# A change to a kernel

A Trainium2 kernel in Tile. Each change is traced through the code before it is run; then its result is given, and at the end why.

## The inputs

From the reference program:

~~~python
D_MODEL = 2048
BATCH = 1
SEQ = 256
DEPTH = 1
MLA_HEADS = 8
QK_NOPE = 128
QK_ROPE = 64
V_HEAD = 128
Q_LORA = 512
KV_LORA = 512
ROPE_THETA = 10000.0
Q_BLOCK = 128
GDN_HEADS = 8
GDN_DK = 128
GDN_DV = 128
CONV_WIDTH = 4
CHUNK = 64
GDN_QK = GDN_HEADS * GDN_DK
GDN_V = GDN_HEADS * GDN_DV
CONV_CH = 2 * GDN_QK + GDN_V
D_FF = ((8 * D_MODEL // 3 + 255) // 256) * 256
EPS = 1e-6
IN_SIZES = (Q_LORA, KV_LORA, QK_ROPE, GDN_QK, GDN_QK, GDN_V, GDN_V, GDN_HEADS, GDN_HEADS, 2 * D_MODEL)
IN_WIDTH = Q_LORA + KV_LORA + QK_ROPE + 2 * GDN_QK + 2 * GDN_V + 2 * GDN_HEADS + 2 * D_MODEL
N_MIXERS = 3
EXPAND = 2
D_INNER = EXPAND * D_MODEL
CHUNK_2 = 128
A_GROUPS = 8
A_GROUP_DIM = D_INNER // A_GROUPS
B_GROUPS = 8
B_GROUP_DIM = D_INNER // B_GROUPS
POOL_WINDOWS = (2, 4, 8, 16)
C_GROUPS = len(POOL_WINDOWS)
C_GROUP_DIM = D_INNER // C_GROUPS
_drawn_inputs = setup_inputs
def setup_inputs(seed=0):
    out = dict(first_inputs(seed))
    for name, value in second_inputs(seed + 1).items():
        if name != "x":
            out[name + "_2"] = value
    return out
def setup_inputs(seed=0):
    import zlib
    import numpy as np
    out = dict(_drawn_inputs(seed))
    spreads = {}
    factors = {'b_ada': 5.264,
     'norm_mix': 8.0,
     'norm_ffn': 8.0,
     'q_a_norm': 8.0,
     'kv_a_norm': 8.0,
     'gdn_norm': 8.0,
     'a_v_gain_2': 6.228}
    for name, (base, spread) in spreads.items():
        noise = np.random.default_rng([zlib.crc32(name.encode()), seed]).standard_normal(out[name].shape)
        drawn = base * np.exp(spread * noise) if base else spread * noise
        out[name] = jnp.asarray(drawn.astype(out[name].dtype))
    for name, factor in factors.items():
        out[name] = (out[name] * factor).astype(out[name].dtype)
    return out
~~~

## The kernel

This version passes the check below. Parts that the changes do not touch are left out, as marked.

~~~python
import math
from collections import deque
from contextlib import ExitStack
import numpy as np
import concourse.bass as bass
import concourse.tile as tile
from concourse import mybir
from concourse._compat import with_exitstack
F32 = mybir.dt.float32
F32R = mybir.dt.float32r
I32 = mybir.dt.int32
AF = mybir.ActivationFunctionType
ALU = mybir.AluOpType
AX = mybir.AxisListType
PSUM = bass.MemoryType.PSUM
P = 128
T = 256
NT = T // P
D = 2048
KD = D // P
DFF = 5632
DIN = 4096
H = 8
EPS = 1e-6
NB = 512
NW = 64
NW2 = 5
BACKLOG = 2.5
C_C, C_NMIX, C_NFFN, C_QN, C_KVN, C_CONV, C_BS = 0, 16, 32, 48, 52, 56, 152
N_COLS = 160
K_ID, K_ONES, K_U, K_STRICT, K_AMASK, K_LEV, K_ROPE = 0, 128, 256, 384, 512, 896, 896 + 2 * 128
N_CONST = K_ROPE + 128
# ... lines 33 to 53 left out
def two_pi_parts():
    rest, parts = 2.0 * math.pi, []
    for _ in range(3):
        e = math.floor(math.log2(rest)) - 11
        part = math.floor(rest / 2.0 ** e) * 2.0 ** e
        parts.append(part)
        rest -= part
    return parts
class Pace:
    PER = {"PE": 0.0, "ACT": 0.00083, "DVE": 0.00105}
    def __init__(self):
        self.t = {"PE": 0.0, "ACT": 0.0, "DVE": 0.0, "POOL": 0.0, "SP": 0.0, "DMA": 0.0}
        self.written, self.read, self.alias = {}, {}, {}
        self.end = 0.0
    def key(self, ap):
        n = ap.tensor.name
        return self.alias.get(n, n)
    def op(self, eng, cost, reads, writes, after=0.0):
        start = self.t[eng]
        r, w = [self.key(a) for a in reads], [self.key(a) for a in writes]
        for k in r + w:
            end, by = self.written.get(k, (0.0, eng))
            if by != eng:
                start = max(start, end)
        for k in w:
            for by, end in self.read.get(k, {}).items():
                if by != eng:
                    start = max(start, end)
        end = start + cost
        self.t[eng] = end
        end += after
        for k in r:
            self.read.setdefault(k, {})[eng] = end
        for k in w:
            self.written[k] = end, eng
            self.read[k] = {}
        self.end = max(self.end, end)
        return end
class Paced:
    def __init__(self, engine, name, pace):
        self.engine, self.name, self.pace = engine, name, pace
    def __getattr__(self, what):
        fn = getattr(self.engine, what)
        def call(*args, **kw):
            aps = [a for a in list(args) + list(kw.values()) if hasattr(a, "tensor")]
            out = kw.get("out", aps[0])
            writes = [out] + ([kw["accum_out"]] if kw.get("accum_out") is not None else [])
            reads = [a for a in aps if all(a is not w for w in writes)]
            n = 1
            for d in out.shape[1:]:
                n *= d
            if what == "dma_start":
                nbytes = n * out.shape[0] * 4
                start = self.pace.t[self.name]
                self.pace.t["DMA"] = max(self.pace.t["DMA"], start)
                self.pace.op("DMA", max(nbytes / 360e3, 0.06), reads, writes, 2.0)
            elif self.name == "PE":
                if what == "transpose":
                    cost = 0.12
                elif aps[1].dtype == F32R:
                    cost = 0.0035 + n / 2400.0
                else:
                    cost = max(0.11, 0.03 + 4 * n / 2400.0)
                self.pace.op("PE", cost, reads, writes, 0.1)
            elif self.name == "POOL":
                self.pace.op("POOL", 0.5, reads, writes)
            elif self.name == "ACT":
                cost = 0.16 + 0.00066 * n + (0.1 if kw.get("accum_out") is not None else 0.0)
                self.pace.op("ACT", cost, reads, writes, 0.1)
            else:
                if what == "tensor_reduce":
                    n = 1
                    for d in kw["in_"].shape[1:]:
                        n *= d
                cost = 0.06 + 0.00105 * n
                if any(hasattr(kw.get(s), "tensor") for s in ("scalar", "scalar1", "scalar2")):
                    cost += 0.06
                elif what in ("tensor_scalar", "tensor_copy") and n > 64:
                    cost = 0.06 + 0.00053 * n
                self.pace.op("DVE", cost, reads, writes, 0.1)
            return fn(*args, **kw)
        return call
@with_exitstack
def block_kernel(ctx, tc, A):
    nc = tc.nc
    pace = Pace()
    pe, act, dve = Paced(nc.tensor, "PE", pace), Paced(nc.scalar, "ACT", pace), Paced(nc.vector, "DVE", pace)
    pool, sync = Paced(nc.gpsimd, "POOL", pace), Paced(nc.sync, "SP", pace)
    ctx.enter_context(tc.manual_schedule())
    cp = ctx.enter_context(tc.tile_pool(name="cp", bufs=1))
    sp = ctx.enter_context(tc.tile_pool(name="sp", bufs=1))
    wk = ctx.enter_context(tc.tile_pool(name="wk", bufs=1))
    first_phase = ExitStack()
    p1 = first_phase.enter_context(tc.tile_pool(name="p1", bufs=1))
    ps_g = ctx.enter_context(tc.tile_pool(name="ps_g", bufs=4, space=PSUM))
    ps_m = ctx.enter_context(tc.tile_pool(name="ps_m", bufs=4, space=PSUM))
    dr = ctx.enter_context(tc.tile_pool(name="dr", bufs=1, space=bass.MemoryType.DRAM))
    count = [0]
    second = []
    def name(s):
        count[0] += 1
        return f"{s}_{count[0]}"
    def wt(shape=(P, NB), dt=F32, s="w"):
        return wk.tile(list(shape), dt, tag="w", bufs=NW, name=name(s))
    def wt2(shape=(P, NB), dt=F32, s="w"):
        return second[0].tile(list(shape), dt, tag="w2", bufs=NW2, name=name(s))
    def small(n, s="s"):
        return cp.tile([P, n], F32, tag=f"small{n}", bufs=3 if n >= 64 else 10, name=name(s))
    def keep(shape, s, dt=F32):
        return cp.tile(list(shape), dt, tag=s, bufs=1, name=s)
    def bc(ap, n):
        return ap.unsqueeze(len(ap.shape)).broadcast_to(list(ap.shape) + [n])
    def mid(ap, n):
        return ap.unsqueeze(1).broadcast_to([ap.shape[0], n, ap.shape[1]])
    now = [0.0]
    banks_free = [0.0] * 4
    def mbank(shape=(P, NB)):
        assert banks_free
        banks_free.remove(min(banks_free))
        return ps_m.tile(list(shape), F32, tag="m", name=name("m"))
    def full(n=1):
        return sum(b <= now[0] for b in banks_free) < n
    def done(n=1):
        for _ in range(n):
            banks_free.append(pace.end)
    cols = keep([P, N_COLS], "cols")
    act.dma_start(out=cols, in_=A["cols"])
    con = keep([P, N_CONST], "con")
    act.dma_start(out=con, in_=A["const"])
    ident = con[:, K_ID:K_ID + P]
    ones = con[:, K_ONES:K_ONES + P]
    umask = con[:, K_U:K_U + P]
    strict = con[:, K_STRICT:K_STRICT + P]
    def rsqrt(m, n, s="rs", iters=3):
        t = cp.tile([P, n], I32, tag=f"rsi{n}", bufs=3, name=name("rsi"))
        y = small(n, s)
        a = small(n, "rsa")
        dve.tensor_scalar(out=t, in0=m.bitcast(I32), scalar1=1, scalar2=None, op0=ALU.logical_shift_right)
        dve.tensor_scalar(out=y.bitcast(I32), in0=t, scalar1=-1, scalar2=0x5F3759DF, op0=ALU.mult, op1=ALU.add)
        for _ in range(iters):
            dve.scalar_tensor_tensor(out=a, in0=y, scalar=-0.5, in1=y, op0=ALU.mult, op1=ALU.mult)
            dve.tensor_tensor(out=a, in0=a, in1=m, op=ALU.mult)
            dve.scalar_tensor_tensor(out=y, in0=a, scalar=1.5, in1=y, op0=ALU.add, op1=ALU.mult)
        return y
    def tanh_half(x, out):
        act.activation(out=out, in_=x, func=AF.Tanh, scale=0.5)
    def copy(out, x):
        act.activation(out=out, in_=x, func=AF.Copy)
    def split(src, s, alloc=None):
        alloc = alloc or wt
        h, l = alloc((P, 4, P), F32R, s + "h"), alloc((P, 4, P), F32R, s + "l")
        copy(h, src)
        dve.tensor_tensor(out=l, in0=src, in1=h.bitcast(F32), op=ALU.subtract)
        return h, l
    def tpose4(nat, n=4):
        b = mbank((P, 4, P))
        for k in range(n):
            pe.transpose(b[:, k, :], nat[:, k * P:(k + 1) * P] if len(nat.shape) == 2 else nat[:, k, :], ident)
        return b
    stream = deque()
    loaded = deque()
    ready = deque()
    RAW, AHEAD = 6, 4
    rings = {}
    def ring(x, s, n):
        rings[s] = rings.get(s, -1) + 1
        pace.alias[x.tensor.name] = f"{s}{rings[s] % n}"
    def load():
        while stream and len(loaded) < RAW:
            src, width, fn = stream.popleft()
            if src is None:
                loaded.append((None, fn))
                continue
            raw = sp.tile([P, 2, width], F32, tag="raw", bufs=RAW, name=name("raw"))
            ring(raw, "raw", RAW)
            sync.dma_start(out=raw, in_=src)
            loaded.append((raw, fn))
    def process():
        load()
        while loaded:
            raw, fn = loaded.popleft()
            if fn is not None:
                pace.end = 0.0
                fn(raw)
                load()
                continue
            h = sp.tile(list(raw.shape), F32R, tag="wh", bufs=AHEAD, name=name("wh"))
            l = sp.tile(list(raw.shape), F32R, tag="wl", bufs=AHEAD, name=name("wl"))
            ring(h, "wh", AHEAD)
            ring(l, "wl", AHEAD)
            copy(h, raw)
            dve.tensor_tensor(out=l, in0=raw, in1=h.bitcast(F32), op=ALU.subtract)
            ready.append((h, l))
            load()
            return
    late = []
    active = []
    ready_at = {}
    def spawn(g, first=False):
        ready_at[id(g)] = pace.end
        active.insert(0 if first else len(active), g)
    def spawn_first(g):
        spawn(g, True)
    def chains(force=False):
        if force:
            events = list(ready_at.values()) + banks_free + [pace.t["DVE"] - BACKLOG]
            events = [e for e in events if e > now[0]]
            now[0] = max(pace.t["PE"], min(events) if events else now[0])
        else:
            now[0] = pace.t["PE"]
        ran = True
        while ran:
            ran = False
            for g in list(active):
                if ready_at.get(id(g), 0.0) > now[0] or pace.t["DVE"] > now[0] + BACKLOG:
                    continue
                pace.end = 0.0
                r = next(g, "done")
                if r == "done":
                    active.remove(g)
                    del ready_at[id(g)]
                elif r != "wait":
                    ready_at[id(g)] = pace.end
                    ran = True
    def tick(mm):
        while len(ready) < AHEAD and (stream or loaded):
            process()
        now_, late[:] = late[:], []
        h, l = ready.popleft()
        mm(h, l, 0)
        for f in now_:
            pace.end = 0.0
            f()
        chains()
        mm(h, l, 1)
        chains()
    def idle():
        now_, late[:] = late[:], []
        for f in now_:
            pace.end = 0.0
            f()
        chains(True)
    def until(cond):
        n = 0
        while not cond():
            idle()
            n += 1
            assert n < 4000
    def settle():
        until(lambda: not late and not active)
    def gemm(units, stat, then, width=NB, u0=0):
        banks = [ps_g.tile([P, width], F32, tag="g", name=name("g")) for _ in range(NT)]
        for b in banks:
            ring(b, "g", 4)
        for u in range(units):
            for i in range(0, 4, 2):
                until(lambda: stat[u0 + u] is not None and None not in stat[u0 + u])
                def mm(h, l, k):
                    for t in range(NT):
                        xh, xl = stat[u0 + u][t]
                        first, last = u == 0 and i + k == 0, u == units - 1 and i + k == 3
                        pe.matmul(banks[t], xh[:, i + k, :], h[:, k, :], start=first, stop=False)
                        pe.matmul(banks[t], xh[:, i + k, :], l[:, k, :], start=False, stop=False)
                        pe.matmul(banks[t], xl[:, i + k, :], h[:, k, :], start=False, stop=last)
                tick(mm)
        late.append(lambda: then(banks))
    def to_stat(dst, t, nat, s, alloc=None):
        while full():
            yield "wait"
        b = tpose4(nat)
        yield 0.0
        dst[t] = split(b, s, alloc)
        done()
        yield 0.6
    w_m = A["w_in_m"]
    NFIRST = 12
    def first_src(b, u):
        return (A["w_in_s"] if b == "s" else w_m[b])[u]
    def weights(src):
        return [(src[u, i], src.shape[4], None) for u in range(src.shape[0]) for i in range(2)]
    acc = {}
    def ada_tile(n, late_):
        return wt((P, n), s="acc") if late_ else p1.tile([P, n], F32, tag="acc", bufs=2, name=name("acc"))
    def ada_start(a, row):
        pool.memset(a, 0.0)
        sync.dma_start(out=a[0:1], in_=row)
    def ada_add(a, raw, k):
        dve.scalar_tensor_tensor(out=a, in0=raw, scalar=cact[:, k:k + 1], in1=a, op0=ALU.mult, op1=ALU.add)
    def ada_first(u):
        def begin(_):
            a = ada_tile(2 * NB, False)
            acc["first", u] = a.rearrange("p (i n) -> p i n", i=2)
            ada_start(acc["first", u], A["b_ada"][0:2, u * NB:(u + 1) * NB].unsqueeze(0))
        def step(k):
            def fn(raw):
                ada_add(acc["first", u].rearrange("p i n -> p (i n)"), raw.rearrange("p i n -> p (i n)"), k)
            return fn
        def end(_):
            spawn(first_h(u))
        return ([(None, 0, begin)] + [(A["w_ada1"][u, k], NB, step(k)) for k in range(KD)]
                + ([(None, 0, end)] if u else []))
    def ada(chunk, late_, after):
        n = NB if late_ else 2 * NB
        def begin(_):
            while chunk in (4, 2) and {4: 3, 2: 4}[chunk] not in rows:
                chains(True)
            a = [ada_tile(n, late_) for _ in range(D // n)]
            acc[chunk, "t"] = a
            for j in range(D // n):
                ada_start(a[j], A["b_ada"][chunk:chunk + 1, j * n:(j + 1) * n])
            acc[chunk] = [a[j * NB // n][:, j * NB % n:j * NB % n + NB] for j in range(4)]
        def step(j, k):
            def fn(raw):
                if late_:
                    for i in range(2):
                        ada_add(acc[chunk][2 * j + i], raw[:, i, :], k)
                else:
                    ada_add(acc[chunk, "t"][j], raw.rearrange("p a b -> p (a b)"), k)
            return fn
        return ([(None, 0, begin)]
                + [(A["w_ada"][chunk - 2, j, k].rearrange("p (a b) -> p a b", a=2), NB, step(j, k))
                   for j in range(2) for k in range(KD)]
                + [(None, 0, lambda _: spawn_first(after(chunk)))])
    rows = {}
    def mod_rows(scale):
        def go(chunk):
            out = []
            for j in range(4):
                while full():
                    yield "wait"
                b = mbank()
                pe.matmul(b, ones, acc[chunk][j], start=True, stop=True)
                yield 0.0
                r = wt(s="modrow")
                act.activation(out=r, in_=b, func=AF.Copy, scale=scale)
                done()
                out.append(r)
                yield 0.0
            rows[chunk] = out
        return go
    def mod_cols(chunk):
        while full():
            yield "wait"
        b = mbank((P, KD))
        for k in range(KD):
            pe.matmul(b[:, k:k + 1], acc[chunk][k // 4][:, (k % 4) * P:(k % 4 + 1) * P], ones[:, 0:1],
                      start=True, stop=True)
        yield 0.0
        o = keep([P, KD], f"mod{chunk}")
        dve.tensor_copy(o, b)
        done()
        yield 0.1
        rows[chunk] = o
    def merge(main, side, upto):
        out, n = [], 0
        for i, e in enumerate(main):
            out.append(e)
            m = min(len(side), -(-(i + 1) * len(side) // upto))
            out += side[n:m]
            n = m
        return out + side[n:]
    first_blocks = ["s"] + list(range(NFIRST))
    FIRST_ORDER = ["s", 0, 1, 2, 3, 4, ("q", 0), 5, ("q", 1), 6, ("kv", 0), 7, ("kv", 2), 8, 9, 10, 11]
    SECOND_ORDER = [12, 13, ("q", 2), ("kv", 1), ("kv", 3), 14, 15, 16, 17]
    stream.extend(ada_first(0))
    for u in range(3):
        m = [e for b in first_blocks for e in weights(first_src(b, slice(u, u + 1)))]
        stream.extend(merge(m, ada_first(u + 1), 2 * NFIRST - 5))
    m = []
    for b in FIRST_ORDER:
        if isinstance(b, tuple):
            m += weights(A["w_u" + b[0]][b[1]])
        else:
            m += weights(first_src(b, slice(3, 4)))
    for b in SECOND_ORDER:
        m += weights(A["w_u" + b[0]][b[1]] if isinstance(b, tuple) else w_m[b])
    for j in range(4):
        m += weights(A["w_o_mla"][j])
    m += [e for j in range(4) for e in weights(A["w_o_gdn"][j])]
    m_o = [e for j in range(4) for e in weights(A["w_o"][j])]
    stream.extend(merge(m, ada(3, False, mod_cols) + ada(4, False, mod_cols) + ada(2, False, mod_rows(0.5)),
                        len(m) - 4))
    stream.extend(m_o)
    stream.extend(merge([e for j in range(2 * DFF // NB) for e in weights(A["w_gate_up"][j])],
                        ada(5, True, mod_rows(1.0)), 160))
    for j in range(4):
        stream.extend(weights(A["w_down"][j]))
    for j in range(24):
        stream.extend(weights(A["a_w_in"][j]))
    for j in range(4):
        stream.extend(weights(A["a_w_out"][j]))
    cact = keep([P, KD], "cact")
    tanh_half(cols[:, C_C:C_C + KD], cact)
    dve.tensor_scalar(out=cact, in0=cact, scalar1=0.5, scalar2=0.5, op0=ALU.mult, op1=ALU.add)
    dve.tensor_tensor(out=cact, in0=cact, in1=cols[:, C_C:C_C + KD], op=ALU.mult)
    xT = []
    for u in range(4):
        row = []
        for t in range(NT):
            x_ = wt((P, 4, P), s="xT")
            act.dma_start(out=x_, in_=A["xT"][:, u, t])
            row.append(x_)
        xT.append(row)
    pos = keep([P, NT], "pos", I32)
    act.dma_start(out=pos, in_=A["positions"])
    gnorm = keep([P, P], "gnorm")
    act.dma_start(out=gnorm, in_=A["gdn_norm"].broadcast_to([P, P]))
    headv = keep([P, 16], "headv")
    act.dma_start(out=headv, in_=A["headv"].broadcast_to([P, 16]))
    ssb = mbank((P, NT, P))
    for t in range(NT):
        for u in range(4):
            sq = wt((P, 4, P), s="sq")
            act.activation(out=sq, in_=xT[u][t], func=AF.Square)
            for k in range(4):
                pe.matmul(ssb[:, t, :], ones, sq[:, k, :], start=u == 0 and k == 0, stop=u == 3 and k == 3)
    def side(n):
        while n > 0:
            load()
            raw, fn = loaded.popleft()
            fn(raw)
            n -= raw is not None
    side(9)
    ms = wt((P, NT, P), s="ms")
    dve.tensor_scalar(out=ms, in0=ssb, scalar1=1.0 / D, scalar2=EPS, op0=ALU.mult, op1=ALU.add)
    done()
# ... lines 480 to 486 left out
    def scale_x(u):
        for t in range(NT):
            dve.tensor_tensor(out=xT[u][t], in0=xT[u][t], in1=mid(rsb[:, t, :], 4), op=ALU.mult)
    hT = [None] * 4
    def first_h(u):
        while full():
            yield "wait"
        b = mbank((P, 2, 4))
        for i in range(2):
            for k in range(4):
                pe.matmul(b[:, i, k:k + 1], acc["first", u][:, i, k * P:(k + 1) * P], ones[:, 0:1],
                          start=True, stop=True)
        yield 0.0
# ... lines 500 to 504 left out
        row = []
# ... lines 506 to 516 left out
    for _ in first_h(0):
# ... lines 518 to 520 left out
    def rope_tables():
        posf = small(NT, "posf")
        dve.tensor_copy(posf, pos)
        for t in range(NT):
# ... lines 525 to 544 left out
            dve.scalar_tensor_tensor(out=r, in0=con[:, K_ROPE + 64:K_ROPE + 128], scalar=2.0 * math.pi, in1=r,
                                     op0=ALU.mult, op1=ALU.add)
            dve.tensor_scalar(out=r, in0=r, scalar1=math.pi, scalar2=-math.pi, op0=ALU.min, op1=ALU.max)
            yield 1.0
        act.activation(out=rope, in_=rope, func=AF.Sin)
        yield 0.0
    def rotate(out, x, t, heads):
        sin = mid(rope[:, t, 0:32], heads)
        cos = mid(rope[:, t, 32:64], heads)
        x1, x2 = x[:, :, 0:32], x[:, :, 32:64]
        for o, a, b, op in ((out[:, :, 0:32], x1, x2, ALU.subtract), (out[:, :, 32:64], x2, x1, ALU.add)):
            tmp = wt((P, heads, 32), s="rt")
            dve.tensor_tensor(out=o, in0=a, in1=cos, op=ALU.mult)
            dve.tensor_tensor(out=tmp, in0=b, in1=sin, op=ALU.mult)
            dve.tensor_tensor(out=o, in0=o, in1=tmp, op=op)
            yield 1.0 if heads > 1 else 0.3
    part = {}
    zero = wt(s="zero")
    pool.memset(zero, 0.0)
    dblk = {}
    for g in range(4):
        for n in "mt":
            dblk[g, n] = dr.tile([P, 4 * P], F32, name=f"dblk{n}{g}")
            act.dma_start(out=dblk[g, n], in_=zero)
    def partial(b, u):
        width = 80 if b == "s" else NB
        def then(banks):
            for t in range(NT):
                if u == 0:
                    part[b, t] = wt((P, width), s="part")
                    copy(part[b, t], banks[t])
                else:
                    dve.tensor_tensor(out=part[b, t], in0=part[b, t], in1=banks[t], op=ALU.add)
        gemm(1, hT, then, width=width, u0=u)
    def last_quarter(b, then):
        def go(banks):
            for t in range(NT):
                dve.tensor_tensor(out=part[b, t], in0=part[b, t], in1=banks[t], op=ALU.add)
            then([part[b, t] for t in range(NT)])
        gemm(1, hT, go, width=80 if b == "s" else NB, u0=3)
    spawn(rope_tables())
    for u in range(3):
# ... lines 587 to 592 left out
    def k_pe():
        for t in range(NT):
            kp = wt((P, 2, 64), s="kp")
            yield from rotate(kp[:, 0:1, :], smallp[:, t, 0:64].unsqueeze(1), t, 1)
            dve.tensor_copy(kp[:, 1, :], kp[:, 0, :])
            yield 0.1
            while full():
                yield "wait"
            b = mbank((P, P))
            pe.transpose(b, kp.rearrange("p a b -> p (a b)"), ident)
            yield 0.0
            k_ = keep([P, P], f"kpT{t}")
# ... lines 605 to 614 left out
    def delta_gates():
# ... lines 616 to 626 left out
        act.activation(out=ab, in_=ab, func=AF.Exp)
        act.activation(out=ab, in_=ab, func=AF.Ln, bias=1.0)
        yield 0.2
        dve.scalar_tensor_tensor(out=a_, in0=a_, scalar=0.0, in1=ab, op0=ALU.max, op1=ALU.add)
        dve.scalar_tensor_tensor(out=gl, in0=a_, scalar=-1.0, in1=mid(ea, NT), op0=ALU.mult, op1=ALU.mult)
        dve.tensor_scalar(out=gnorm, in0=gnorm, scalar1=0.5, scalar2=None, op0=ALU.mult)
        yield 0.4
        while full():
            yield "wait"
        b = mbank((P, NT * H))
        pe.matmul(b, umask, gl.rearrange("p t h -> p (t h)"), start=True, stop=True)
        yield 0.0
# ... lines 639 to 643 left out
    def small_done(nat):
        for t in range(NT):
            dve.tensor_copy(smallp[:, t, :], nat[t])
        spawn(delta_gates())
        spawn(k_pe())
# ... lines 649 to 659 left out
        row = []
# ... lines 661 to 703 left out
    def spill(tiles, s):
        d = dr.tile([len(tiles), P, NB], F32, name=f"spill_{s}")
        for i, x in enumerate(tiles):
            sync.dma_start(out=d[i], in_=x)
        def back():
            out = [wt(s=s) for _ in tiles]
            for i, x in enumerate(out):
                sync.dma_start(out=x, in_=d[i])
            return out
        return back
# ... lines 714 to 717 left out
    def v_part(nat, half):
        cv = []
        if callable(nat):
            while len(quarters) < 1:
                yield "wait"
            nat = nat()
            yield 0.0
        yield from conv_block(nat, 16 + 4 * half, cv)
        for g in (2 * half, 2 * half + 1):
            while full() or not gates_done:
                yield "wait"
            b = mbank((P, NT, 2, P))
            for n in range(NT):
                for i in range(2):
                    pe.transpose(b[:, n, i, :], cv[g % 2][:, i, n * P:(n + 1) * P], ident)
            yield 0.0
            o = wt((P, NT, 2, P), s="vb")
# ... lines 735 to 742 left out
    def blocks16(ap):
        return [bass.AP(tensor=ap.tensor, offset=ap.offset + s * P, ap=[[16 * 4 * P + 16, 8], [4 * P, 16], [1, 16]])
                for s in range(4)]
    def solve16(half):
        bl, tm, tt = inv[half][:3]
        for i in range(1, 16):
            dve.tensor_tensor(out=tt[:, 0:i, 0:i], in0=tm[:, 0:i, 0:i].rearrange("p j c -> p c j"),
                              in1=bl[:, i, 0:i].unsqueeze(1).broadcast_to([64, i, i]), op=ALU.mult)
            dve.tensor_reduce(out=tm[:, i, 0:i], in_=tt[:, 0:i, 0:i], axis=AX.X, op=ALU.add, negate=True)
            if i % 4 == 3:
                yield 1.8
        dve.tensor_copy(tt, tm.rearrange("p a b -> p b a"))
        yield 0.2
        inv[half].append("solved")
    small_cache = {}
    quarters = []
    FLIGHT = 2
    def bc_small(tile3, hs):
        key = (id(tile3), hs.start)
        if key not in small_cache:
            s = cp.tile([P, NT, 2], F32, tag="scol", bufs=14, name=name("scol"))
            dve.tensor_copy(s, tile3[:, :, hs])
            small_cache[key] = s
        return bc(small_cache[key].rearrange("p a b -> p (a b)"), P)
    def flat(x):
        return x.rearrange("p a b c -> p (a b) c")
    def gdn(nat, g):
        S4 = (P, NT, 2, P)
        F4 = (P, 4, P)
        hs = slice(2 * g, 2 * g + 2)
        half, q = g // 2, g % 2
        while g - len(quarters) >= FLIGHT:
            yield "wait"
        if callable(nat):
            nat = nat()
            yield 0.0
        conv = conv_block(nat, 4 * g, cv := [])
        while not gates_done:
            yield "wait"
        yield next(conv)
        gu = wt(S4, s="gu")
        dve.tensor_tensor(out=flat(gu), in0=mid(umask, 4), in1=bc_small(gl, hs), op=ALU.mult)
        yield 0.6
        yield from conv
        qT, kT = cv
        while full():
            yield "wait"
        grow = mbank(F4)
        pe.matmul(grow.rearrange("p a c -> p (a c)"), ones, gu.rearrange("p a b c -> p (a b c)"),
                  start=True, stop=True)
        yield 0.0
# ... lines 794 to 799 left out
        while full():
            yield "wait"
        b = mbank(S4)
        for n in range(NT):
            for i in range(2):
                pe.transpose(b[:, n, i, :], kT[:, i, n * P:(n + 1) * P], ident)
        en = wt(F4, s="en")
        dve.tensor_scalar(out=en, in0=d, scalar1=0.0, scalar2=None, op0=ALU.max)
        dve.tensor_scalar(out=d, in0=d, scalar1=0.0, scalar2=None, op0=ALU.min)
        yield 0.6
# ... lines 810 to 833 left out
        b = tpose4(kn)
        bq = mbank((P, 4))
        for n in range(NT):
            for i in range(2):
                pe.matmul(bq[:, 2 * n + i:2 * n + i + 1], sq2[:, i, n * P:(n + 1) * P], ones[:, 0:1],
                          start=True, stop=True)
        kd = wt(F4, s="kd")
# ... lines 841 to 852 left out
        rq = cp.tile([P, 4], F32, tag="rq", bufs=4, name=name("rq"))
        dve.tensor_copy(rq, rsqrt(ss, 4, "rq"))
        yield 1.5
        while full():
            yield "wait"
        kk = mbank(F4)
        for s in range(4):
            pe.matmul(kk[:, s, :], knT[:, s, :], knT[:, s, :], start=True, stop=True)
        dve.tensor_tensor(out=d, in0=d, in1=mid(umask, 4), op=ALU.mult)
        yield 0.6
        L = wt(F4, s="L")
# ... lines 864 to 866 left out
        ld = dr.tile([P, 4 * P], F32, name=f"ld{g}")
        sync.dma_start(out=ld, in_=L.rearrange("p a b -> p (a b)"))
        while full():
            yield "wait"
        kq = mbank(F4)
        for n in range(NT):
            for i in range(2):
# ... lines 874 to 876 left out
        at = wt(F4, s="at")
        dve.tensor_tensor(out=at, in0=kq, in1=d, op=ALU.mult)
        done()
        if q == 0:
            inv[half] = [p1.tile([64, 16, 16], F32, tag=f"inv{i}", bufs=1, name=name("inv")) for i in range(3)]
            tm = inv[half][1]
            pool.memset(tm, 0.0)
            pool.memset(tm.rearrange("p a b -> p (a b)")[:, ::17], 1.0)
        while half not in inv:
            yield "wait"
        bl, tm, tt = inv[half][:3]
        yield 0.6
        for s, src in enumerate(blocks16(ld)):
            sync.dma_start(out=bl[32 * q + 8 * s:32 * q + 8 * s + 8], in_=src)
        inv[half].append("in")
        def masked(lev):
            o = wt(F4, s="Lb")
            dve.tensor_tensor(out=o, in0=L, in1=mid(con[:, K_LEV + lev * P:K_LEV + (lev + 1) * P], 4), op=ALU.mult)
            return o
        Lb = masked(0)
        yield 0.6
        if q == 1:
            while inv[half].count("in") < 2:
                yield "wait"
            yield from solve16(half)
        else:
            while "solved" not in inv[half]:
                yield "wait"
        Dm = wt(F4, s="Dm")
        Dt = wt(F4, s="Dt")
        for src, dst, n in ((tt, Dm, "m"), (tm, Dt, "t")):
            for s, o in enumerate(blocks16(dblk[g, n])):
                sync.dma_start(out=o, in_=src[32 * q + 8 * s:32 * q + 8 * s + 8])
        yield 0.0
        yield 0.0
        for src, dst, n in ((tt, Dm, "m"), (tm, Dt, "t")):
            sync.dma_start(out=dst.rearrange("p a b -> p (a b)"), in_=dblk[g, n])
        yield 0.0
        yield 0.0
        for lev in range(2):
            while full():
                yield "wait"
            X = mbank(F4)
# ... lines 920 to 930 left out
            Y = mbank(F4)
            for s in range(4):
                pe.matmul(Y[:, s, :], Dt[:, s, :], Xs[:, s, :], start=True, stop=True)
            Z = mbank(F4)
# ... lines 935 to 944 left out
        X = mbank((P, 4, hh))
# ... lines 946 to 954 left out
        Y = mbank((P, 4, hh))
# ... lines 956 to 960 left out
        yield 0.0
        while g not in vb or full(2):
            yield "wait"
        v_ = flat(vb[g])
        u = mbank((P, 2, P))
        for i in range(2):
            pe.matmul(u[:, i, :], Dm[:, i, :], v_[:, i, :], start=True, stop=True)
        w_ = mbank((P, 2, P))
        for i in range(2):
            pe.matmul(w_[:, i, :], kbg[:, i, :], Dm[:, 2 + i, :], start=True, stop=True)
# ... lines 971 to 979 left out
        S = mbank((P, 2, P))
# ... lines 981 to 988 left out
        while full():
            yield "wait"
        u = mbank((P, 2, P))
        for i in range(2):
            pe.matmul(u[:, i, :], Dm[:, 2 + i, :], v_[:, 2 + i, :], start=True, stop=False)
            pe.matmul(u[:, i, :], wT[:, i, :], S1[:, i, :], start=False, stop=True)
        yield 0.0
        copy(v1, u)
        done()
        yield 0.0
        while full():
            yield "wait"
        o = mbank(F4)
        for i in range(2):
            pe.matmul(o[:, i, :], at[:, i, :], u0[:, i, :], start=True, stop=True)
        for i in range(2):
            pe.matmul(o[:, 2 + i, :], qg[:, i, :], S1[:, i, :], start=True, stop=False)
            pe.matmul(o[:, 2 + i, :], at[:, 2 + i, :], v1[:, i, :], start=False, stop=True)
        yield 0.0
        sq = wt(F4, s="osq")
# ... lines 1009 to 1019 left out
        on = wt(F4, s="on")
        for s in range(4):
            act.activation(out=on[:, s, :], in_=o[:, s, :], func=AF.Copy, scale=r[:, s:s + 1])
        done()
        while half not in zz:
            yield "wait"
        z_ = zz[half]()
        yield 0.0
        yield 0.0
        for t in range(NT):
            if (half, t) not in ynat:
                ynat[half, t] = wt(F4, s="ynat")
            dve.tensor_tensor(out=ynat[half, t][:, 2 * q:2 * q + 2, :], in0=on[:, 2 * t:2 * t + 2, :],
# ... lines 1033 to 1036 left out
        if ynat[half, "n"] == 2:
            for t in range(NT):
                yield from to_stat(ybT[half], t, ynat[half, t], "yb")
    yaT = [[None] * NT for _ in range(2)]
    qpT = [None] * NT
    scale = float(192 ** -0.5)
    amask = con[:, K_AMASK:K_AMASK + 3 * P]
    def mla_natural(banks, r, s):
        out = []
        for t in range(NT):
            nat = wt(s=s)
            act.activation(out=nat, in_=banks[t], func=AF.Copy, scale=r[:, t:t + 1])
            out.append(nat)
        return out
    def transposed(nat, s, out):
        for t in range(NT):
            while full():
                yield "wait"
            b = tpose4(nat[t])
            yield 0.0
            o = wt((P, 4, P), s=s)
            copy(o, b)
            done()
            out.append(o)
            yield 0.0
    def q_pe(nat):
        for t in range(NT):
            r = wt(s="qpr")
            yield from rotate(r.rearrange("p (h d) -> p h d", h=H), nat[t].rearrange("p (h d) -> p h d", h=H), t, H)
            o = []
            while full():
# ... lines 1068 to 1076 left out
    def attention(hb):
        hi = [wt((P, 4, P), F32R, "yah") for _ in range(NT)]
        lo = [wt((P, 4, P), F32R, "yal") for _ in range(NT)]
        for i in range(4):
            h = 4 * hb + i
            r0 = 64 * (h % 2)
            while (full() or None in qpT or None in kpT or len(heads["q", hb]) < 2 or len(heads["k", hb]) < 2
                   or ("v", hb) not in heads):
                yield "wait"
            qn, kn, v = heads["q", hb], heads["k", hb], heads["v", hb]
            s = mbank((P, 3 * P))
            for j, (t, tk) in enumerate(((0, 0), (1, 0), (1, 1))):
                pe.matmul(s[:, j * P:(j + 1) * P], qn[t][:, i, :], kn[tk][:, i, :], start=True, stop=False)
                pe.matmul(s[:, j * P:(j + 1) * P], qpT[t][r0:r0 + 64, h // 2, :], kpT[tk][r0:r0 + 64, :],
                          start=False, stop=True)
            yield 0.0
            p = wt((P, 3 * P), s="p")
            dve.tensor_tensor(out=p, in0=s, in1=amask, op=ALU.add)
            done()
            mx = small(2, "mx")
            dve.tensor_reduce(out=mx[:, 0:1], in_=p[:, 0:P], axis=AX.X, op=ALU.max)
            dve.tensor_reduce(out=mx[:, 1:2], in_=p[:, P:3 * P], axis=AX.X, op=ALU.max)
            dve.tensor_scalar(out=mx, in0=mx, scalar1=-scale, scalar2=None, op0=ALU.mult)
            yield 1.2
            sm = small(2, "sm")
            for j, c in ((0, slice(0, P)), (1, slice(P, 3 * P))):
                act.activation(out=p[:, c], in_=p[:, c], func=AF.Exp, bias=mx[:, j:j + 1], scale=scale,
                               accum_out=sm[:, j:j + 1])
            yield 0.0
            dve.reciprocal(sm, sm)
            for j, c in ((0, slice(0, P)), (1, slice(P, 3 * P))):
                act.activation(out=p[:, c], in_=p[:, c], func=AF.Copy, scale=sm[:, j:j + 1])
            yield 0.1
# ... lines 1110 to 1117 left out
            while full():
                yield "wait"
            o = mbank((P, 2, P))
            pe.matmul(o[:, 0, :], v[0][:, i * P:(i + 1) * P], pT[:, 0, :], start=True, stop=True)
            pe.matmul(o[:, 1, :], v[0][:, i * P:(i + 1) * P], pT[:, 1, :], start=True, stop=False)
            pe.matmul(o[:, 1, :], v[1][:, i * P:(i + 1) * P], pT[:, 2, :], start=False, stop=True)
            yield 0.0
            for t in range(NT):
# ... lines 1126 to 1134 left out
    def z_block(half):
        def then(nat):
            def go():
                tiles = []
                for t in range(NT):
                    th = wt((P, 4, P), s="zth")
                    tanh_half(nat[t], th.rearrange("p a b -> p (a b)"))
                    yield 0.0
                    o = wt((P, 4, P), s="zz")
                    dve.scalar_tensor_tensor(out=o.rearrange("p a b -> p (a b)"),
                                             in0=th.rearrange("p a b -> p (a b)"),
                                             scalar=1.0, in1=nat[t], op0=ALU.add, op1=ALU.mult)
                    dve.tensor_tensor(out=o, in0=o, in1=mid(gnorm, 4), op=ALU.mult)
                    tiles.append(o.rearrange("p a b -> p (a b)"))
                    yield 1.2
                zz[half] = spill(tiles, f"z{half}")
                yield 0.0
            spawn(go())
        return then
    def gate_a(j):
        def then(nat):
            for t in range(NT):
                tanh_half(nat[t], nat[t])
                ma[j, t] = nat[t]
        return then
    def q_block(hb):
        def then(banks):
            heads["q", hb] = []
            spawn(transposed(mla_natural(banks, lora_r["cq"], "qn"), "qnT", heads["q", hb]))
        return then
    def k_block(hb):
        def then(banks):
            heads["k", hb] = []
            spawn(transposed(mla_natural(banks, lora_r["ck"], "kn"), "knT", heads["k", hb]))
        return then
    def v_block(hb):
        def then(banks):
            heads["v", hb] = mla_natural(banks, lora_r["ck"], "va")
            spawn(attention(hb))
        return then
    thens = {
        "s": small_done,
        0: lambda nat: spawn_first(lora(nat, C_QN, "cq", cqT)),
        1: lambda nat: spawn_first(lora(nat, C_KVN, "ck", ckT)),
        2: lambda nat: spawn(v_part(nat, 0)),
        3: lambda nat: spawn(gdn(nat, 0)),
# ... lines 1181 to 1191 left out
    def up_block(b):
        x, s = (cqT, "cq") if b[0] == "q" else (ckT, "ck")
        until(lambda: s in lora_r)
        gemm(1, x, thens[b])
    for b in FIRST_ORDER:
        if isinstance(b, tuple):
            up_block(b)
        else:
            last_quarter(b, thens[b])
    def gate_b(into, j):
        def then(banks):
            for t in range(NT):
                into[j, t] = wt(s="gate")
                tanh_half(banks[t], into[j, t])
        return then
    for b in SECOND_ORDER:
        if isinstance(b, tuple):
            up_block(b)
        else:
            gemm(4, hT, gate_b(ma, b - 10) if b < 14 else gate_b(gb, b - 14))
    def out_a(j):
        def then(banks):
            for t in range(NT):
                dve.scalar_tensor_tensor(out=ma[j, t], in0=ma[j, t], scalar=1.0, in1=banks[t],
                                         op0=ALU.add, op1=ALU.mult)
        return then
# ... lines 1218 to 1220 left out
    def out_b(j):
        def then(banks):
            for t in range(NT):
                dve.scalar_tensor_tensor(out=gb[j, t], in0=gb[j, t], scalar=1.0, in1=banks[t],
                                         op0=ALU.add, op1=ALU.mult)
                dve.tensor_tensor(out=gb[j, t], in0=gb[j, t], in1=ma[j, t], op=ALU.add)
                spawn_first(to_stat(mixT[j], t, gb[j, t], "mix"))
        return then
    for j in range(4):
        gemm(2, ybT, out_b(j))
    x1d = dr.tile([4, NT, P, NB], F32, name="x1d")
    ssn = keep([P, NT, 4], "ssn")
    x1T = [[None] * NT for _ in range(4)]
    until(lambda: 2 in rows)
    def x1_block(j, xin):
        def then(banks):
            for t in range(NT):
                tmp = wt(s="gm")
                dve.tensor_tensor(out=tmp, in0=banks[t], in1=rows[2][j], op=ALU.mult)
                dve.tensor_tensor(out=xin[t], in0=xin[t], in1=tmp, op=ALU.add)
                act.activation(out=tmp, in_=xin[t], func=AF.Square, accum_out=ssn[:, t, j:j + 1])
                spawn_first(go(t))
        def go(t):
            while full():
                yield "wait"
            b = tpose4(xin[t])
            sync.dma_start(out=x1d[j, t], in_=xin[t])
            yield 0.0
            o = wt((P, 4, P), s="x1T")
            copy(o, b)
            done()
            x1T[j][t] = o
            yield 0.0
# ... lines 1254 to 1264 left out
    def rms_cols(ss3, n=D):
        tot = small(NT, "tot")
        dve.tensor_reduce(out=tot, in_=ss3, axis=AX.X, op=ALU.add)
        dve.tensor_scalar(out=tot, in0=tot, scalar1=1.0 / n, scalar2=EPS, op0=ALU.mult, op1=ALU.add)
        return tot
# ... lines 1270 to 1280 left out
        row = []
# ... lines 1282 to 1291 left out
    second.append(ctx.enter_context(tc.tile_pool(name="wk2", bufs=1)))
    NF = DFF // NB
    aT = [[None] * NT for _ in range(NF)]
    sg = {}
    def gate_ff(j):
        def then(banks):
            for t in range(NT):
                sg[j, t] = wt(s="sg")
                act.activation(out=sg[j, t], in_=banks[t], func=AF.Silu)
        return then
    def up_ff(j):
        def then(banks):
            for t in range(NT):
                dve.tensor_tensor(out=sg[j, t], in0=sg[j, t], in1=banks[t], op=ALU.mult)
                spawn(to_stat(aT[j], t, sg[j, t], "aT", wt2 if 2 * j + t < 2 else wt))
        return then
# ... lines 1308 to 1312 left out
    yd = dr.tile([4, NT, P, NB], F32, name="yd")
    gT = [[None] * NT for _ in range(4)]
    def x2_block(j, x1, fn, an):
        def then(banks):
            for t in range(NT):
                tmp = wt(s="gd")
                dve.tensor_tensor(out=tmp, in0=banks[t], in1=rows[5][j], op=ALU.mult)
                dve.tensor_tensor(out=tmp, in0=tmp, in1=x1[t], op=ALU.add)
                spawn(go(t, tmp))
        def go(t, tmp):
            y = wt(s="y3")
            dve.tensor_tensor(out=y, in0=tmp, in1=fn, op=ALU.mult)
            ya_ = wt(s="y3a")
            dve.tensor_tensor(out=ya_, in0=y, in1=an, op=ALU.mult)
            yield 1.2
            act.activation(out=tmp, in_=tmp, func=AF.Square, accum_out=ssx[:, t, j:j + 1])
            act.activation(out=x1[t], in_=y, func=AF.Square, accum_out=ssy[:, t, j:j + 1])
            sync.dma_start(out=yd[j, t], in_=y)
            yield from to_stat(gT[j], t, ya_, "gT")
# ... lines 1332 to 1337 left out
        fn, an = wt(s="fn"), wt(s="an")
# ... lines 1339 to 1348 left out
    def norms():
        dve.tensor_copy(r3, rsqrt(rms_cols(ssx), NT, "rx"))
        m3 = small(NT, "m3")
        dve.tensor_reduce(out=m3, in_=ssy, axis=AX.X, op=ALU.add)
        dve.tensor_tensor(out=m3, in0=m3, in1=r3, op=ALU.mult)
        dve.tensor_tensor(out=m3, in0=m3, in1=r3, op=ALU.mult)
        dve.tensor_scalar(out=m3, in0=m3, scalar1=1.0 / D, scalar2=EPS, op0=ALU.mult, op1=ALU.add)
        dve.tensor_tensor(out=rg, in0=rsqrt(m3, NT, "rh"), in1=r3, op=ALU.mult)
    ssv = keep([P, NT, 8], "ssv")
    vn = {}
    def v_gm(g):
        def then(banks):
            if g == 0:
                norms()
            for t in range(NT):
                vn[g, t] = wt(s="vn")
                act.activation(out=vn[g, t], in_=banks[t], func=AF.Gelu_apprx_tanh, scale=rg[:, t:t + 1])
            for t in range(NT):
                sq = wt(s="vsq")
                act.activation(out=sq, in_=vn[g, t], func=AF.Square, accum_out=ssv[:, t, g:g + 1])
        return then
# ... lines 1370 to 1392 left out
    def u_gm(g):
        def then(banks):
            us = []
            for t in range(NT):
                us.append(wt(s="u"))
                act.activation(out=us[t], in_=banks[t], func=AF.Gelu_apprx_tanh, scale=rg[:, t:t + 1])
            def go():
                for t in range(NT):
                    while (g, t) not in sv:
                        yield "wait"
                    dve.scalar_tensor_tensor(out=sv[g, t], in0=sv[g, t], scalar=cols[:, C_BS + g:C_BS + g + 1],
                                             in1=us[t], op0=ALU.add, op1=ALU.mult)
                    yield 0.6
            spawn(go())
        return then
    def gate_gm(g):
        def then(banks):
            ss = []
            for t in range(NT):
                ss.append(wt(s="sg"))
                act.activation(out=ss[t], in_=banks[t], func=AF.Silu, scale=rg[:, t:t + 1])
            def go(t):
                dve.tensor_tensor(out=sv[g, t], in0=sv[g, t], in1=ss[t], op=ALU.mult)
                yield 0.6
                yield from to_stat(yT[g], t, sv[g, t], "yT")
            for t in range(NT):
                spawn(go(t))
# ... lines 1420 to 1428 left out
    xo = {}
    def o_block(j, yr, fn):
        def then(banks):
            for t in range(NT):
                o = yr[t]
                dve.scalar_tensor_tensor(out=o, in0=o, scalar=r3[:, t:t + 1], in1=banks[t], op0=ALU.mult, op1=ALU.add)
                sq = wt(s="osq")
                act.activation(out=sq, in_=o, func=AF.Square, accum_out=sso[:, t, j:j + 1])
                xo[j, t] = wt(s="xo")
                dve.tensor_tensor(out=xo[j, t], in0=o, in1=fn, op=ALU.mult)
        return then
    for j in range(4):
        fn = wt(s="fn2")
# ... lines 1442 to 1455 left out
def prepare(inputs):
    f = {k: np.asarray(v) for k, v in inputs.items()}
    def units(w, nb=NB):
        k, n = w.shape
        return w.reshape(k // (4 * P), 2, 2, P, n // nb, nb).transpose(4, 0, 1, 3, 2, 5)
    def col(v):
        return v.reshape(-1, P).T
# ... lines 1463 to 1508 left out
def kernel(**inputs):
# ... lines 1510 to 1513 left out
    for n, a in prepare(inputs).items():
        a = np.ascontiguousarray(a)
        arrays[f"in_{n}"] = a
        aps[n] = nc.dram_tensor(f"in_{n}", a.shape, mybir.dt.from_np(a.dtype), kind="ExternalInput").ap()
    aps["out"] = nc.dram_tensor("out_0", (NT, P, D), F32, kind="ExternalOutput").ap()
# ... lines 1519 to 1523 left out
~~~

## The check

Each version is built for the chip and then run in the instruction-level simulator with its race detector on. The run must end, and the outputs must be finite and agree with the reference within bounds. A version can fail by a data race, a semaphore race, a deadlock, NaN or inf, wrong values, a read of memory that it has not written, or a refusal by the build. The simulator fills memory that was never written with NaN and refuses most reads of bytes that still belong to an earlier tile. Tile gives a tile its slot at its first write; tiles of one tag take their slots in the order in which the code first writes them, while other ready work may be reordered; a deadlock over slots is found when the kernel is built.

## Change 1, to the kernel above

~~~diff
--- before.py
+++ after.py
@@ -214,12 +214,13 @@
     loaded = deque()
     ready = deque()
     RAW, AHEAD = 6, 4
+    held = [0]
     rings = {}
     def ring(x, s, n):
         rings[s] = rings.get(s, -1) + 1
         pace.alias[x.tensor.name] = f"{s}{rings[s] % n}"
     def load():
-        while stream and len(loaded) < RAW:
+        while stream and len(loaded) + held[0] < RAW:
             src, width, fn = stream.popleft()
             if src is None:
                 loaded.append((None, fn))
@@ -361,12 +362,12 @@
             acc[chunk, "t"] = a
             for j in range(D // n):
                 ada_start(a[j], A["b_ada"][chunk:chunk + 1, j * n:(j + 1) * n])
-            acc[chunk] = [a[j * NB // n][:, j * NB % n:j * NB % n + NB] for j in range(4)]
+            acc[chunk] = [(a[j * NB // n][:, j * NB % n:j * NB % n + NB], ones) for j in range(4)]
         def step(j, k):
             def fn(raw):
                 if late_:
                     for i in range(2):
-                        ada_add(acc[chunk][2 * j + i], raw[:, i, :], k)
+                        ada_add(acc[chunk][2 * j + i][0], raw[:, i, :], k)
                 else:
                     ada_add(acc[chunk, "t"][j], raw.rearrange("p a b -> p (a b)"), k)
             return fn
@@ -374,6 +375,38 @@
                 + [(A["w_ada"][chunk - 2, j, k].rearrange("p (a b) -> p a b", a=2), NB, step(j, k))
                    for j in range(2) for k in range(KD)]
                 + [(None, 0, lambda _: spawn_first(after(chunk)))])
+    def ada_pe(chunk, after):
+        st = {}
+        def begin(_):
+            while not banks_free:
+                chains(True)
+            st["b"] = mbank()
+            st["bias"] = wt(s="bias")
+            sync.dma_start(out=st["bias"][0:P:32, :], in_=A["b_ada"][chunk].rearrange("(j n) -> j n", j=4))
+        def step(j, k):
+            def fn(raw):
+                st[j] = raw
+                held[0] = 1 - j
+                if j == 1:
+                    for i in range(4):
+                        pe.matmul(st["b"][32 * i:32 * i + 1, :], cact[:, k:k + 1], st[i // 2][:, i % 2, :],
+                                  start=k == 0, stop=k == KD - 1)
+            return fn
+        def end(_):
+            spawn_first(go())
+        def go():
+            r = st["bias"]
+            for i in range(4):
+                s = slice(32 * i, 32 * i + 1)
+                dve.tensor_tensor(out=r[s, :], in0=st["b"][s, :], in1=r[s, :], op=ALU.add)
+            done()
+            acc[chunk] = [(r[32 * i:32 * i + 1, :], ones[32 * i:32 * i + 1, :]) for i in range(4)]
+            yield 0.0
+            yield from after(chunk)
+        return ([(None, 0, begin)]
+                + [(A["w_ada"][chunk - 2, j, k].rearrange("p (a b) -> p a b", a=2), NB, step(j, k))
+                   for k in range(KD) for j in range(2)]
+                + [(None, 0, end)])
     rows = {}
     def mod_rows(scale):
         def go(chunk):
@@ -382,7 +415,8 @@
                 while full():
                     yield "wait"
                 b = mbank()
-                pe.matmul(b, ones, acc[chunk][j], start=True, stop=True)
+                x, o = acc[chunk][j]
+                pe.matmul(b, o, x, start=True, stop=True)
                 yield 0.0
                 r = wt(s="modrow")
                 act.activation(out=r, in_=b, func=AF.Copy, scale=scale)
@@ -396,8 +430,8 @@
             yield "wait"
         b = mbank((P, KD))
         for k in range(KD):
-            pe.matmul(b[:, k:k + 1], acc[chunk][k // 4][:, (k % 4) * P:(k % 4 + 1) * P], ones[:, 0:1],
-                      start=True, stop=True)
+            x, o = acc[chunk][k // 4]
+            pe.matmul(b[:, k:k + 1], x[:, (k % 4) * P:(k % 4 + 1) * P], o[:, 0:1], start=True, stop=True)
         yield 0.0
         o = keep([P, KD], f"mod{chunk}")
         dve.tensor_copy(o, b)
@@ -431,7 +465,7 @@
         m += weights(A["w_o_mla"][j])
     m += [e for j in range(4) for e in weights(A["w_o_gdn"][j])]
     m_o = [e for j in range(4) for e in weights(A["w_o"][j])]
-    stream.extend(merge(m, ada(3, False, mod_cols) + ada(4, False, mod_cols) + ada(2, False, mod_rows(0.5)),
+    stream.extend(merge(m, ada_pe(3, mod_cols) + ada_pe(4, mod_cols) + ada_pe(2, mod_rows(0.5)),
                         len(m) - 4))
     stream.extend(m_o)
     stream.extend(merge([e for j in range(2 * DFF // NB) for e in weights(A["w_gate_up"][j])],
~~~

### Trace

1. The diff in order.
- `held = [0]`, and `load` now bounds `len(loaded) + held[0]` by `RAW` = 6: tag `raw`.
- In `ada`, `acc[chunk]` becomes pairs (tile slice, `ones`), and the late step indexes `[0]`.
- New `ada_pe`: one `m` bank per chunk, one `w` tile `bias`, 64 one-column matmuls over 32 raw tiles, four DVE adds, then `after`.
- `mod_rows` and `mod_cols` take the stationary or moving ones-operand from the pair.
- The stream uses `ada_pe` for chunks 3, 4 and 2; chunk 5 keeps `ada`.

2. Raw slots: can the held tile `st[0]` be overwritten before its matmuls? At (k=0, j=0) `process` pops one tile, five remain in `loaded`, and `fn` sets `held[0] = 1 - 0 = 1`. `load()` then tests 5 + 1 < 6, which is false, so nothing is loaded. A weight tile between the two steps is popped, leaving four; its copy and subtract are issued and one more load brings 5 + 1. At j=1 the four matmuls read `st[0]` and `st[1]`, `held[0]` becomes 0, and `load` refills. k=8 and k=15 behave alike, the last ending at 0. At most six tiles are live. Markers with `src is None` also occupy `loaded`, which only lowers the live count. The partner of a held tile is always reached, since `process` pops in stream order. No slot cycle follows from these lines.

3. Shape and tiling of the accumulation. `pe.matmul(st["b"][32 * i:32 * i + 1, :], cact[:, k:k + 1], st[i // 2][:, i % 2, :], ...)` has K=128, M=1, N=512: output 512 × 4 = 2048 bytes, exactly one bank. Output starts at partitions 0, 32, 64, 96, legal column tiles. Does `start` at i=1 clear i=0's sums? The Trainium skill's PSUM page states that the clearing covers the bank times the 32-partition quadrants written; each i has its own quadrant, so `start=k == 0` touches only its own. All four use every row, and different column tiles may share a bank. Index check: i=0,1 come from j=0 and i=2,3 from j=1, matching the old `acc[chunk][2 * j + i]`. `cact` is finished by `dve.tensor_tensor(out=cact, ...)` before the stream reaches this point.

4. The bias. `st["bias"][0:P:32, :]` is written by a DMA with four rows from `b_ada[chunk]`, reshaped to 4 × 512 = 2048. Only rows 0, 32, 64, 96 are written. Are others read? `r[s, :]` with `s = slice(32 * i, 32 * i + 1)` and `r[32 * i:32 * i + 1, :]` name just those. The DVE add takes one PSUM and one SBUF input from the same start partition: permitted. The sum is written in place before `acc[chunk]` publishes it.

5. The held bank. `begin` loops until `banks_free` is non-empty, then `mbank()` takes one; `done()` returns it in `go` after the four adds are issued. So for a chunk's length three banks remain for the chains. `full(2)` before `u` and `w_` still can pass with three. Guards for `X`, `Y`, `Z` lie partly in omitted lines, so whether any of them wants all four cannot be read. `begin` of chunk 4 follows `end` of chunk 3 immediately; it takes another free bank or calls `chains(True)`, where `go` runs first because of `spawn_first`. `go` has no waiting condition before `done()`, so the old bank comes back. The dropped `while chunk in (4, 2)` guarded the two `acc` slots in `p1`, which these chunks no longer use; the new results each have their own `bias` tile among 64 `w` slots.

6. `mod_rows` for chunk 2: `pe.matmul(b, o, x)` with K=1 and o = `ones[32i:32i+1, :]`, x the matching row. Both operands start at partition 32i, a legal row tile. The product broadcasts the row to 128 partitions, as summing 128 partial rows did before. Each j calls its own `mbank()`, so two row tiles never share a bank here. For chunk 5 the pair holds full `ones`, K=128, with the old meaning.

7. `mod_cols` for chunks 3 and 4 has one `b = mbank((P, KD))` for all sixteen matmuls. By hand: k=0..3 use `acc[chunk][0]`, operands at partition 0, row tile 0. k=4..7 use `acc[chunk][1]`, partition 32, row tile 32. k=8..11 use row tile 64, k=12..15 row tile 96. Every one writes `b[:, k:k + 1]`, all 128 partitions of the same bank. Before the change every operand spanned 128 rows, so all used the whole array.

8. Does anything order k=3 against k=4? Both are issued in the same loop with no yield, no other engine's instruction and no dependency between columns 3 and 4. The only order is the TensorE queue. The PSUM page of the Trainium skill says different row tiles may not access one bank at once and that software must synchronise them; it records a collision error for wider writes and silently wrong sums at one or two columns. These writes are one column wide. Tile's same-bank tracking adds only queue order between two TensorE instructions, which does not suffice across row tiles. The pair (k=3, k=4) therefore conflicts, as do (k=7, k=8) and (k=11, k=12).

9. Could the passing `attention` show that this is harmless? There a K=128 matmul precedes a K=64 one at `r0` = 0 or 64 into the same bank. The full-height matmul occupies the rows that the smaller one needs, so those are not disjoint row tiles of one mode. In `mod_cols` the rows 0–31 and 32–63 are disjoint and may run together. The analogy does not close the question.

10. Weighing. Slots, clearing, bias rows and values close. Bank pressure has an unseen part, but no cycle appears in the printed lines. The definite fault is in `mod_cols`, first met at chunk 3: unordered writes from separate row tiles into one PSUM bank. The expected outcome is a reported data race; the remaining doubt is whether the detector distinguishes row tiles.

Verdict before the run: it fails with a data race (chance of passing: 17 in 100).

### Result

The version failed with a data race.

~~~text
PsumBankConflict: PSUM bank conflict (core 0): PE WRITE(m_888_3959) and the earlier PE WRITE(m_888_3959) both use PSUM bank 7, partitions 0-31, and nothing orders them: the earlier instruction is PE instruction #1739 and engine PE is only synchronized with PE instructions through #1718. PSUM collision: two Tensor Engine matmuls from different row tiles (stationary operands at SBUF partitions 0 and 32, tiling mode 32x128) write the same PSUM bank quadrant (partitions 0-127 and 0-127) without ordering. The PE array runs different row tiles of one tiling mode concurrently; on trn2 this is NRT error 1004 (PSUM_COLLISION) at 4 or more fp32 columns per matmul and silently wrong sums at 1-2 columns.
Prior Instruction I-3963 :  PE Matmult out=[dt.float32@m_888_3959_set+3:[[16, 128], [1, 1]]] in=[dt.float32@con_79_set+128:[[1280, 1], [1, 1]], dt.float32@bias_472_2126_set+384:[[512, 1], [1, 128]]] start_tensor_calc=True stop_tensor_calc=True tile_size=(32, 128) tile_position=(0, 0) 
Current Instruction I-3964 :  PE Matmult out=[dt.float32@m_888_3959_set+4:[[16, 128], [1, 1]]] in=[dt.float32@con_79_set+41088:[[1280, 1], [1, 1]], dt.float32@bias_472_2126_set+16384:[[512, 1], [1, 128]]] start_tensor_calc=True stop_tensor_calc=True tile_size=(32, 128) tile_position=(32, 0) 
~~~

## Trying a fix

Steps 7 and 8 of the trace found this fault. I-3963 writes column 3 of `m_888_3959` from tile position (0, 0), and I-3964 writes column 4 from (32, 0): k=3 against k=4 in `mod_cols`. Each row tile needs its own bank tile, as `mod_rows` already has.

~~~diff
--- before.py
+++ after.py
@@ -427,16 +427,17 @@
         return go
     def mod_cols(chunk):
-        while full():
-            yield "wait"
-        b = mbank((P, KD))
-        for k in range(KD):
-            x, o = acc[chunk][k // 4]
-            pe.matmul(b[:, k:k + 1], x[:, (k % 4) * P:(k % 4 + 1) * P], o[:, 0:1], start=True, stop=True)
-        yield 0.0
-        o = keep([P, KD], f"mod{chunk}")
-        dve.tensor_copy(o, b)
-        done()
-        yield 0.1
-        rows[chunk] = o
+        out = keep([P, KD], f"mod{chunk}")
+        for j in range(4):
+            while full():
+                yield "wait"
+            b = mbank((P, 4))
+            x, o = acc[chunk][j]
+            for k in range(4):
+                pe.matmul(b[:, k:k + 1], x[:, k * P:(k + 1) * P], o[:, 0:1], start=True, stop=True)
+            yield 0.0
+            dve.tensor_copy(out[:, 4 * j:4 * j + 4], b)
+            done()
+            yield 0.1
+        rows[chunk] = out
     def merge(main, side, upto):
         out, n = [], 0
~~~

Each `b` now receives four writes from one row tile, and a reused bank waits for the DVE copy of its earlier tile. Columns 4j to 4j+3 keep their old values. The chain still holds one bank at a time but asks four times, so `rows[3]` and `rows[4]` appear a few turns later. Left-out readers likely come well after that. Slot order shifts slightly, and chunks 4 and 2 have not been shown to run; both risks look small. Chance of passing: 85 in 100.

The patched version passed the check.

The run confirms that splitting `mod_cols` over four bank tiles removes the conflict, and that chunks 4 and 2 also pass; the patched version was not run on a chip. The patch cures the fault: no bank tile of `mod_cols` now receives writes from two row tiles. It gives up the single bank and single copy for four guarded turns. That left-out readers come later was a guess. A bank tile for each row tile is one way to meet the rule, not a need; ordering the row tiles' writes beyond the queue would also meet it.

## Why change 1 failed

The rule that decides the case is in the message and on the Trainium skill's PSUM page: different row tiles of one tiling mode can run concurrently and must not write one bank × quadrant unordered. Before the change every `mod_cols` matmul contracted over all 128 partitions, so the one bank saw no second row tile.

The fault could reach a chip's results: these writes are one column wide, and the page gives silently wrong sums at 1-2 columns (not run on a chip).

The trace in hindsight. The verdict was right. Steps 7 and 8 decided it.

Step 5 is false in one place: "`begin` of chunk 4 follows `end` of chunk 3 immediately". `merge` receives 3 × 34 = 102 side entries against `len(m) - 4` = 120 − 4 = 116, so each main entry admits at most one side entry and a weight entry lies between. The bank conclusion does not depend on it. That step also rested partly on left-out guards for `X`, `Y` and `Z`.

The result settles the doubt in step 10: the detector does distinguish row tiles. Step 6's separate banks and step 4's four bias rows hold in the patched version, which keeps both parts as they were.

To carry over. When a change narrows matmul operands to a few partitions starting at 0, 32, 64 or 96, list the row tile and the output bank of each matmul. Two row tiles of one tiling mode writing one bank × quadrant with only queue order between them conflict, even in different columns.
